# A change to a kernel

A Trainium2 kernel in raw Bass. Each change is traced through the code before it is run; then its result is given, and at the end why.

## The inputs

From the reference program:

~~~python
D_MODEL = 1024
BATCH = 1
SEQ = 512
DEPTH = 2
DEC_BATCH = 8
DEC_SEQ = 1
PAST_LEN = 4096
PAGE_SIZE = 128
GLA_HEADS = 4
GLA_DK = 48
GLA_DV = 96
GLA_LOWRANK = 16
GLA_TAU = 16.0
RET_HEADS = 4
RET_DK = 48
RET_DV = 96
ROPE_BASE = 10000.0
HGRN_HEADS = 4
HGRN_DK = 64
HGRN_DV = 64
MIX_WIDTH = GLA_HEADS * GLA_DV + RET_HEADS * RET_DV + HGRN_HEADS * HGRN_DV
IN_SIZES = (GLA_HEADS * GLA_DK, GLA_HEADS * GLA_DK, GLA_HEADS * GLA_DV, GLA_HEADS * GLA_DV, GLA_LOWRANK,
            RET_HEADS * RET_DK, RET_HEADS * RET_DK, RET_HEADS * RET_DV, RET_HEADS * RET_DV,
            HGRN_HEADS * HGRN_DK, HGRN_HEADS * HGRN_DK, HGRN_HEADS * HGRN_DV, HGRN_HEADS * HGRN_DV)
N_IN = sum(IN_SIZES)
CHUNK = 64
PEER_HEADS = 8
PEER_DQ = 256
N_KEYS = 128
N_EXPERTS = N_KEYS * N_KEYS
PEER_TOPK = 16
PEER_BLOCK = 128
PLE_DIM = 256
ALPHA = (2 * DEPTH) ** 0.25
BETA = (8 * DEPTH) ** -0.25
NORM_EPS = 1e-5
kernel_name = 'hymba_gla_retnet_hgrn2_peer_step'
~~~

The reference program's inputs, by name, type and shape:

~~~text
x_prompt: float32 [1, 512, 1024]
x_sample: float32 [8, 1, 1024]
p_prompt: float32 [2, 1, 512, 256]
p_sample: float32 [2, 8, 1, 256]
state_gla: float32 [2, 8, 4, 48, 96]
state_ret: float32 [2, 8, 4, 48, 96]
state_hgrn: float32 [2, 8, 4, 64, 64]
w_in: float32 [2, 1024, 3344]
gla_w_gate: float32 [2, 16, 192]
gla_b_gate: float32 [2, 192]
gla_norm: float32 [2, 4, 96]
ret_norm: float32 [2, 4, 96]
hgrn_lb_logits: float32 [2, 256]
hgrn_norm: float32 [2, 4, 64]
w_out: float32 [2, 1024, 1024]
ln1_g: float32 [2, 1024]
ln1_b: float32 [2, 1024]
ln2_g: float32 [2, 1024]
ln2_b: float32 [2, 1024]
peer_w_q: float32 [2, 1024, 2048]
peer_subkeys: float32 [2, 8, 2, 128, 128]
peer_u: float32 [2, 16384, 1024]
peer_v: float32 [2, 16384, 1024]
ple_proj: float32 [2, 256, 1024]
ple_gate: float32 [2, 1024, 1024]
~~~

## The kernel

This version passes the check below. Parts that the changes do not touch are left out, as marked.

~~~python
import concourse.bass as bass
from concourse import mybir
from contextlib import ExitStack
D, T, NP, NS = 1024, 520, 512, 8
KT = D // 128
HP, HT = 256, 264
CH = 16
NC = HP // CH
CT = 128 // CH
DEPTH = 2
ALPHA = (2 * DEPTH) ** 0.25
EPS = 1e-5
PH, TOPK, NKEY = 8, 16, 128
SLOTS = PH * TOPK
NEXP = NKEY * NKEY
STEPS4 = 4
WID = [128, 128, 128, 128, 8]
TILES = [[0, 1], [2, 3, 4]]
WIDTH = [HP, HT]
RU, RV = 6, 6
LAG = 24
AHEAD = 1
DV = [96, 96, 64, 64, 96, 96]
VCOL = [0, 192, 768, 896, 384, 576]
SEQ = [4, 5, 0, 1, 2, 3]
STEPS = [[0, 1], [2, 3], [4, 5, 6, 7], [8, 9, 10, 11], [12, 13, 14, 15], []]
HEADS = {4: [4, 5], 5: [6, 7], 0: [0, 1], 1: [2, 3], 2: [8], 3: [9]}
ORDER = [s for f in SEQ for s in HEADS[f]]
ZGATE = {4: 12, 5: 14, 6: 13, 7: 15, 0: 0, 1: 4, 2: 1, 3: 5, 8: 2, 9: 8}
EARLY, LATE = [5, 6, 7, 8], [0, 1, 2, 3, 4, 9]
FEATURES = ["hf0", "hf1", "glr", "hq0", "hq1", "gk0", "gk1", "gq0", "gq1", "rq0", "rq1", "rk0", "rk1"]
ZSLOT = {"hf0": 2, "hf1": 3, "hq0": 10, "hq1": 11, "gk0": 4, "gk1": 5, "gq0": 8, "gq1": 9,
         "rq0": 12, "rq1": 13, "rk0": 14, "rk1": 15}
ROTATED = [[0], [1], [2, 3], []]
SLOTW, WSLOT = 3, 2560
I_V, I_GATE, I_WOUT, I_Q, I_PG, ITEMS = 7, 11, 16, 20, 32, 36
CONSTS = {}
_at = 0
for _n, _w in (("ident", 128), ("perm", 128), ("onesg", 96), ("onesh", 128), ("dmat", 512), ("cos", 520),
               ("sin", 520), ("chunkmask", HT), ("mask16", 8), ("causal", 256), ("rqdec", 256),
               ("rkdec", 256), ("headsel", 62), ("g128", 2), ("gam", 2), ("eye8", 64), ("eps", 1),
               ("iota", 16)):
    CONSTS[_n] = (_at, _w)
    _at += _w
NCONST = _at
NSMALL = 268
def item_width(i):
    if I_WOUT <= i < I_Q or i >= I_PG:
        return WSLOT
    return 512 if I_Q <= i < I_PG and (i - I_Q) % 3 == 2 else 2048
ROWS = []
FIRST = {}
STEP_AT = []
# ... lines 54 to 61 left out
NROW = len(ROWS)
STEP_AT.append(NROW)
NTICK = NROW + LAG + 1
def ends_group(v):
    if not 0 <= v < NROW:
        return None
    kind, g, j = ROWS[v]
    return g if kind == "b" and j == SLOTS - 1 else None
BLOCK_ROWS = [v for v in range(NROW) if ROWS[v][0] == "b"]
SCALED_NO = {v: k + 1 for k, v in enumerate(BLOCK_ROWS)}
def groups_before(v):
    return len({r[:2] for r in ROWS[:v]})
def tile_of(g):
    return (g // 2 % 2) * 2 + g % 2
EMBED = {0: ("e0", 0, 0, [0, 1]), 1: ("e1", 0, 1, [2, 3, 4]), 2: ("e2", 1, 0, [0, 1]),
         3: ("e3", 1, 1, [2, 4]), 4: ("e4", 1, 1, [3])}
BEFORE = [[], [0], [1], [2]]
MIXED = [1, 2, 3, None]
AFTER = [[], [], [], [3]]
LN_NO, X1_NO, X2_NO, X_NO = {}, {}, {}, {}
def _number():
    def mixer(s):
        for n in TILES[s % 2]:
            LN_NO["m", s, n] = len(LN_NO) + 1
            X1_NO[s, n] = len(X1_NO) + 1
    def embedding(e):
        for n in EMBED[e][3]:
            LN_NO["e", e, n] = len(LN_NO) + 1
            X2_NO[e, n] = len(X2_NO) + 1
        for n in EMBED[e][3]:
            X_NO[e, n] = len(X_NO) + 1
# ... lines 93 to 102 left out
def gate_no(e, c, n):
    tiles = EMBED[e][3]
    return 4 * (X_NO[e, tiles[0]] - 1) + c * len(tiles) + tiles.index(n)
def embedded(e, n):
    return gate_no(e, 3, n) + 1
SOURCE = {2: 0, 3: 1}
LNP_NO = {("m", 0): 1, ("m", 1): 2, ("e", 0): 3, ("m", 2): 4, ("e", 1): 5, ("m", 3): 6, ("e", 2): 7, ("e", 3): 7,
          ("e", 4): 7}
FOLLOW = {"z": [("zd", 1)], "rot": [("rotd", 1)], "sc": [("sp", 1), ("lw", 1), ("px", 2)], "b": [("kt", 1), ("ky", 2), ("dl", 3)],
# ... lines 112 to 129 left out
        before = HEADS[SEQ[i - 1]] if i else []
# ... lines 131 to 144 left out
def embedding_stages(e):
    tiles = EMBED[e][3]
    out = [(("ln2", e, n), 4.0) for n in tiles]
    out += [(("n2", e, n), 4.0) for n in tiles]
    out += [(("x2t", e, n), 4.0) for n in tiles]
    out += [(("pg", e, c, n), 4.4 if n < 4 else 3.0) for c in range(4) for n in tiles]
    return out
TICK = {}
SPREAD, SEARCHED = 256, 68
TURNED = SEARCHED + 36
def _spread(stages, first, last):
    total = sum(w for _, w in stages)
    at = 0.0
    for key, w in stages:
        TICK[key] = first + int(at / total * (last - first))
        for name, ticks in FOLLOW.get(key[0], []):
            TICK[(name,) + key[1:]] = TICK[key] + ticks
        at += w
def _cut(stages, key):
    at = [k for k, _ in stages].index(key)
    return stages[:at], stages[at:]
# ... lines 166 to 189 left out
SEARCH = {}
def _searches(g, ticks):
    for i in range(PH * 4):
        SEARCH.setdefault(ticks[i], []).append((g, i // 4, i % 4))
SEARCHED_FIRST = 2
# ... lines 195 to 209 left out
SAMPLE_TURN = {}
# ... lines 211 to 221 left out
SIGNALS = """sigm_ready abs_ready log1p_ready hdiff_ready hlog_ready b_ready dec_ready eq_ready ek_ready kq_ready
# ... lines 223 to 226 left out
DMASIGNALS = "consts_loaded small_loaded lnp_loaded pt_loaded ss_loaded ss_stored y_stored".split()
def build(nc, x_in, wstream, ptab, small, lnp, lblog, st_in, consts, utab, vtab, y_out, st_p, st_s):
    fp32, i32, u32 = mybir.dt.float32, mybir.dt.int32, mybir.dt.uint32
    ALU = mybir.AluOpType
    ACT = mybir.ActivationFunctionType
    AX = mybir.AxisListType
    ctx = ExitStack()
    with ctx:
        def sb(name, *shape, dt=fp32):
            return ctx.enter_context(nc.sbuf_tensor(name, list(shape), dt))
        X = sb("X", 128, 5, D)
        XT = sb("XT", 128, KT, HT)
        C = sb("C", 128, NCONST)
        WR = sb("WR", 128, SLOTW, WSLOT)
        SM = sb("SM", 128, NSMALL)
        LB = sb("LB", 128, 16)
        ST = sb("ST", 128, 5, 16)
        GU = sb("GU", 128, RU, D)
        GV = sb("GV", 128, RV, D)
        YT = sb("YT", 128, D)
        R = sb("R", 128, 16272)
        def view(at, *dims):
            n = 1
            for d in dims:
                n *= d
            v = R[:, at:at + n]
            if len(dims) == 1:
                return v
            names = "abcde"[:len(dims)]
            return v.rearrange(f"p ({' '.join(names)}) -> p {' '.join(names)}",
                               **{names[i]: dims[i] for i in range(1, len(dims))})
        Z = view(0, 16, HT)
        OT = view(4224, 10, HT)
        V = view(6864, 3, D)
        P = view(9936, 2, 4, NC, CH)
        S = view(11984, NC, 96)
        T1 = view(9936, 4, HT)
        T2 = view(10992, 4, HT)
        ROT = view(12100, HT)
        KM = view(13520, 2, CT, 128)
        SCT = view(15568, 2, 2, 128)
        SR = view(16080, 2, 96)
        VS = slice(32, 32 + NS)
        KMS = X[VS, 4, :].rearrange("p (c d) -> p c d", c=NS)
        SCROWS = slice(64, 64 + 2 * CH)
        SCCOPY = X[SCROWS, 4, 0:HP]
        QT = view(0, 8, HT)
        SC = [view(4224, 2 * PH * NKEY), view(13520, 2 * PH * NKEY)]
        LNP = view(6864, 2, D)
        PT = view(9936, 2, HT)
        SS = sb("SS", 128, NS, 96)
        RS = sb("RS", 128, HT)
        DEC = sb("DEC", 128, 4, NC + NS)
        CAR = sb("CAR", 128, 6, 96)
        FIN = sb("FIN", 128, 2, 96)
        SG = view(12400, 2, 256)
        SCS = view(12912, 2, 2 * NKEY)
        EQT = sb("EQT", 128, 2, TOPK, TOPK)
        CAND = EQT[:, 0]
        VV = sb("VV", 128, 2, TOPK)
        II = sb("II", 128, 2, TOPK, dt=u32)
        IF = sb("IF", 128, 2, TOPK)
        BEST = sb("BEST", 128, TOPK)
        CI = sb("CI", 128, TOPK, dt=u32)
        CAB = sb("CAB", 128, 2, TOPK, dt=u32)
        ABF = sb("ABF", 128, 2, TOPK)
        SEL = sb("SEL", 128, 2, TOPK)
        EF = sb("EF", 128, TOPK)
        SUM = sb("SUM", 128, 2)
        IDX = sb("IDX", 128, 3, SLOTS, dt=i32)
        GATE = sb("GATE", 128, 3, SLOTS)
        SCORE = sb("SCORE", 128, 2, SLOTS)
        WGT = sb("WGT", 128, 2, SLOTS)
        EFS = sb("EFS", 128, 2, TOPK)
        GQ = sb("GQ", 128, 2, TOPK)
        SQS = sb("SQS", 128, 2, 2)
        IDXS = sb("IDXS", 128, NS, dt=i32)
        GATES = sb("GATES", 128, NS)
        SSH = sb("SSH", 128, 2, NS)
        SSC = sb("SSC", 128, NS)
        WS = sb("WS", 128, NS)
        WS8 = sb("WS8", 128, NS, NS)
        A = [ctx.enter_context(nc.psum_tensor(f"A{i}", [128, 512], fp32)) for i in range(3)]
        DB = [ctx.enter_context(nc.psum_tensor(f"D{i}", [128, 512], fp32)) for i in range(2)]
        SCP = ctx.enter_context(nc.psum_tensor("SCP", [128, 512], fp32))
        Y = ctx.enter_context(nc.psum_tensor("Y", [128, D], fp32))
        BANKS = {"A": A, "D": DB}
        SCSUM = SCP[SCROWS, 0:HP].rearrange("p (c j) -> p c j", j=CH)
        SCB = sb("SCB", 128, 2, CH, 2)
        sems = {n: ctx.enter_context(nc.semaphore(n)) for n in SIGNALS + DMASIGNALS}
        full = {r: ctx.enter_context(nc.semaphore(f"{r}_full")) for r in "AD"}
        free = {r: ctx.enter_context(nc.semaphore(f"{r}_free")) for r in "AD"}
        w_loaded = [ctx.enter_context(nc.semaphore(f"w_loaded{i}")) for i in range(SLOTW)]
        u_fetched = [ctx.enter_context(nc.semaphore(f"u_fetched{i}")) for i in range(RU)]
        v_fetched = [ctx.enter_context(nc.semaphore(f"v_fetched{i}")) for i in range(RV)]
        s_stored = [ctx.enter_context(nc.semaphore(f"s_stored{i}")) for i in range(2)]
        block = ctx.enter_context(nc.Block())
        def const(name, rows=128):
            at, n = CONSTS[name]
            return C[0:rows, at:at + n]
        ident = const("ident")
        iota16 = const("iota")
        JOB, COUNT = {}, {"A": 0, "D": 0}
        ITEM, LAST_USE = {}, []
        def wait_full(eng, *name):
            ring, j = JOB[name]
            eng.wait_ge(full[ring], j + 1)
            return BANKS[ring][j % len(BANKS[ring])]
        def wait_emptied(eng, *name):
            ring, j = JOB[name]
            eng.wait_ge(free[ring], j + 1)
        DRAINED = {"A": 0, "D": 0}
        def next_drained(ring, j):
            assert j == DRAINED[ring], (ring, j)
            DRAINED[ring] += 1
        def roots(s):
            if s in (1, 3):
                return Z[:, 8 + s // 2, :]
            return OT[:, 8, :] if s in (5, 7) else RS
        def quarter(step):
            return step // 4, 3 - step % 4
        def oplace(f, h):
            if f in (2, 3):
                return 8 + f - 2, h * 64, 64
            return (2 * f + h if f < 2 else 4 + 2 * (f - 4) + h), 0, 96
        def vcols(f, h):
            return slice(VCOL[f] + h * DV[f], VCOL[f] + (h + 1) * DV[f])
        def value_rows(n):
            return VS if n == 4 else slice(0, 128)
        def heads_before(i):
            return HEADS[SEQ[i - 1]] if i else []
        def gates_in(i):
            return heads_before(i) + (HEADS[SEQ[5]] if i == 5 else [])
        class Paced:
            def __init__(self, stages):
                self.stages = stages
                self.key = next(stages, None)
            def run(self, tick=None):
                while self.key is not None and (tick is None or TICK[self.key] <= tick):
                    self.key = next(self.stages, None)
        def beside(mixer, embedding):
            yield from mixer(0)
            for s in range(STEPS4):
                for e in BEFORE[s]:
                    yield from embedding(e)
                if MIXED[s] is not None:
                    yield from mixer(MIXED[s])
                for e in AFTER[s]:
                    yield from embedding(e)
        @block.tensor
        def _(pe):
            def bank(ring, *name):
                j = COUNT[ring]
                JOB[name] = (ring, j)
                COUNT[ring] = j + 1
                n = len(BANKS[ring])
                if j >= n:
                    pe.wait_ge(free[ring], j - n + 1)
                return BANKS[ring][j % n]
            def done(last, *name):
                last.then_inc(full[JOB[name][0]], 1)
            def weights(*name):
                i = ITEM[name] = len(LAST_USE)
                LAST_USE.append(None)
                pe.wait_ge(w_loaded[i % SLOTW], 16 * (i // SLOTW + 1))
                return WR[:, i % SLOTW, :]
            def last_use(item, *name):
                LAST_USE[ITEM[item]] = name
            def turn(kind, s, n, at, rings):
                w = WID[n]
                for kg in range(2):
                    b = bank(rings[kg], kind, s, n, kg)
                    for k in range(4):
                        last = nc.tensor.transpose(b[:, k * w:(k + 1) * w],
                                                   X[0:w, n, (4 * kg + k) * 128:(4 * kg + k + 1) * 128],
                                                   ident[0:w, 0:w])
                    done(last, kind, s, n, kg)
# ... lines 404 to 406 left out
                def project(wt, c, *name):
                    wv = wt[:, 0:2048].rearrange("p (k n) -> p k n", k=KT)
                    b = bank("A", *name)
                    for k in range(KT):
                        last = nc.tensor.matmul(b[:, 0:w], wv[:, k, c * 128:(c + 1) * 128], XT[:, k, 0:w],
                                                start=(k == 0), stop=(k == KT - 1))
                    done(last, *name)
# ... lines 414 to 465 left out
                def mean_squares(hd):
                    rows = 96 if hd < 8 else 128
                    pe.wait_ge(sems["sq_ready"], 10 * s + ORDER.index(hd) + 1)
                    b = bank("A", "ms", s, hd)
                    done(nc.tensor.matmul(b[0:rows, 0:w], const("onesg" if hd < 8 else "onesh", rows),
                                          roots(hd)[0:rows, 0:w], start=True, stop=True), "ms", s, hd)
# ... lines 472 to 687 left out
            def accumulate(v):
# ... lines 689 to 698 left out
                else:
                    if j == 0:
                        pe.wait_ge(sems["sample_w"], g + 1)
                    pe.wait_ge(v_fetched[v % RV], 16 * (v // RV + 1))
                    for half in range(2):
                        c = slice(half * 512, (half + 1) * 512)
# ... lines 705 to 707 left out
            def turn_back(g):
                for half, copied in enumerate(("yt_act", "yt_dve")):
                    pe.wait_ge(sems[copied], g + 1)
                    for k in range(4 * half, 4 * half + 4):
                        c = slice(k * 128, (k + 1) * 128)
                        last = nc.tensor.transpose(Y[:, c], YT[:, c], ident)
                last.then_inc(sems["y_back"], 1)
# ... lines 715 to 746 left out
        def _(sp):
# ... lines 748 to 752 left out
            def item(L, i, *name):
                at = ITEM[name]
                if at >= SLOTW:
                    wait_full(sp, *LAST_USE[at - SLOTW])
                n = item_width(i)
                sp.dma_start(WR[:, at % SLOTW, 0:n], wstream[L, i, :, 0:n]).then_inc(w_loaded[at % SLOTW], 16)
            def norm(L, which):
                for j in range(2):
                    sp.dma_start(LNP[:, j, :], lnp[L, 2 * which + j:2 * which + j + 1, :].to_broadcast([128, D])) \
                        .then_inc(sems["lnp_loaded"], 16)
# ... lines 763 to 779 left out
                def new_states(i):
                    f = SEQ[i]
                    wait_emptied(sp, "dls", s, f, 1)
                    sp.dma_start(st_s[L, f], SS[:, :, :]).then_inc(sems["ss_stored"], 16)
                    if i < 5:
                        wait_full(sp, "os", s, f, 1)
                        sp.wait_ge(sems["ss_stored"], 16 * (6 * L + i + 1))
                        sp.dma_start(SS[:, :, :], st_in[L, SEQ[i + 1]]).then_inc(sems["ss_loaded"], 16)
                    sp.wait_ge(sems["s_ready"], 6 * s + i + 1)
                    sp.dma_start(st_p[L, f], FIN[:, i % 2, :]).then_inc(s_stored[i % 2], 16)
# ... lines 790 to 806 left out
            def embedding(e):
                for c in range(4):
                    item(EMBED[e][1], I_PG + c, "pg", e, c)
            def norm_of_embedding(e, after):
                _, L, hf, _ = EMBED[e]
                sp.wait_ge(sems["x1_ready"], X1_NO[after, TILES[after % 2][-1]])
                norm(L, 1)
                sp.dma_start(PT[:, :, 0:WIDTH[hf]], ptab[L, :, :, hf * HP:hf * HP + WIDTH[hf]]) \
                    .then_inc(sems["pt_loaded"], 16)
            def outputs(e):
                for n in EMBED[e][3]:
                    sp.wait_ge(sems["sg_used"], embedded(e, n))
                    w = WID[n]
                    sp.dma_start(y_out[n * 128:n * 128 + w], X[0:w, n, :]).then_inc(sems["y_stored"], 16)
# ... lines 821 to 830 left out
            wait_full(sp, "pp", 2, 3, 1)
            sp.dma_start(PT[:, :, :], ptab[1, :, :, HP:T]).then_inc(sems["pt_loaded"], 16)
            outputs(2)
            embedding(3)
# ... lines 835 to 842 left out
        def _(pool):
# ... lines 844 to 846 left out
                def squares(hd):
                    rows, t = 96 if hd < 8 else 128, ORDER.index(hd)
                    if (t or s) and roots(hd) is RS:
                        pool.wait_ge(sems["on_scaled"], 10 * s + t)
                    if 4 <= hd < 8:
                        wait_emptied(pool, "mu", s, hd)
                    nc.gpsimd.tensor_tensor(roots(hd)[0:rows, 0:w], OT[0:rows, hd, 0:w], OT[0:rows, hd, 0:w],
                                            ALU.mult).then_inc(sems["sq_ready"], 1)
                def gated(hd):
                    rows = 96 if hd < 8 else 128
                    pool.wait_ge(sems["on_scaled"], 10 * s + ORDER.index(hd) + 1)
                    wait_emptied(pool, "g", s, hd)
                    nc.gpsimd.tensor_tensor(OT[0:rows, hd, 0:w], OT[0:rows, hd, 0:w], Z[0:rows, ZGATE[hd], 0:w],
                                            ALU.mult).then_inc(sems["on_ready"], 1)
# ... lines 861 to 876 left out
            def embedding(e):
                yield from ()
            def fetch(ring, table, fetched, places, i):
                kind, g, j = ROWS[i]
                idx = IDX[:, g % 3, j:j + 1] if kind == "b" else IDXS[:, j:j + 1]
                pool.indirect_dma_start(ring[:, i % places, :], None, table,
                                        bass.IndirectOffsetOnAxis(ap=idx, axis=0)).then_inc(fetched[i % places], 16)
            def fetch_u(i):
                kind, g, j = ROWS[i]
                if kind == "b" and j % TOPK == 0:
                    pool.wait_ge(sems["idx_ready"], PH * g + j // TOPK + 1)
                if kind == "s" and j == 0:
                    pool.wait_ge(sems["sample_idx"], g + 1)
                if i >= RU:
                    pool.wait_ge(sems["u_used"], i - RU + 1)
                fetch(GU, utab, u_fetched, RU, i)
            def fetch_v(i):
                if i >= RV:
                    pool.wait_ge(sems["v_used"], i - RV + 1)
                fetch(GV, vtab, v_fetched, RV, i)
            pool.wait_ge(sems["consts_loaded"], 64)
# ... lines 898 to 908 left out
        def _(act):
            def emptied(ins, *name):
                next_drained(*JOB[name])
                ins.then_inc(free[JOB[name][0]], 1)
            def from_turn(kind, s, n, l, kg):
                w = WID[n]
                b = wait_full(act, kind, s, n, kg)
                emptied(nc.scalar.activation(XT[:, 4 * kg:4 * kg + 4, l * 128:l * 128 + w],
                                             b[:, 0:4 * w].rearrange("p (k t) -> p k t", k=4), ACT.Copy),
                        kind, s, n, kg)
            def rstd(no, n):
                w = WID[n]
                act.wait_ge(sems["mv_ready"], no)
                nc.scalar.activation(ST[0:w, n, 14:15], ST[0:w, n, 13:14], ACT.Ln, bias=const("eps", w))
                act.drain()
                nc.scalar.activation(ST[0:w, n, 15:16], ST[0:w, n, 14:15], ACT.Exp, scale=-0.5) \
                    .then_inc(sems["rstd_ready"], 1)
            def mixer(s):
# ... lines 927 to 942 left out
                def value(i, l):
                    rows = value_rows(tiles[l])
                    b = wait_full(act, "v", s, i, l)
                    emptied(nc.scalar.activation(V[rows, l, i * 256:(i + 1) * 256], b[rows, 0:256], ACT.Copy),
                            "v", s, i, l)
# ... lines 948 to 975 left out
                def pexp(step):
                    wd = 4 * quarter(step)[1] + 4
                    act.wait_ge(sems["min_ready"], 16 * s + step + 1)
                    p = P[:, step % 2, :, :, 0:wd]
                    nc.scalar.activation(p, p, ACT.Exp).then_inc(sems["pexp_ready"], 1)
                def head_norms(heads):
                    for hd in heads:
                        rows, r = 96 if hd < 8 else 128, roots(hd)
                        b = wait_full(act, "ms", s, hd)
                        emptied(nc.scalar.activation(r[0:rows, 0:w], b[0:rows, 0:w], ACT.Ln,
                                                     bias=const("eps", rows)), "ms", s, hd)
                    act.drain()
                    for hd in heads:
                        rows, r = 96 if hd < 8 else 128, roots(hd)
                        nc.scalar.activation(r[0:rows, 0:w], r[0:rows, 0:w], ACT.Exp, scale=-0.5) \
                            .then_inc(sems["rms_ready"], 1)
                def output(kind, f, h):
                    c0, c1 = (HP, HT) if kind == "os" else (0, HP)
                    at, r0, rows = oplace(f, h)
                    b = wait_full(act, kind, s, f, h)
                    emptied(nc.scalar.activation(OT[r0:r0 + rows, at, c0:c1], b[r0:r0 + rows, 0:c1 - c0], ACT.Copy),
                            kind, s, f, h)
# ... lines 998 to 1001 left out
                for i, f in enumerate(SEQ):
# ... lines 1003 to 1030 left out
                    if 1 <= i < 5:
# ... lines 1032 to 1035 left out
                        elif s:
                            wait_full(act, "turn", s - 1, 3)
                        nc.scalar.activation(SCCOPY, SCP[SCROWS, 0:HP], ACT.Copy).then_inc(sems["sc_copied"], 1)
                    head_norms(heads_before(i))
                    yield "os", s, i
# ... lines 1041 to 1066 left out
                def scores(c):
                    for l in range(2):
                        b = wait_full(act, "s", s, c, l)
                        emptied(nc.scalar.activation(SC[l][:, c * 512:(c + 1) * 512], b[:, :], ACT.Copy),
                                "s", s, c, l)
                    if hf:
                        b = wait_full(act, "s", s, c, 2)
                        for hh in range(2):
                            r = slice(32 * ((2 * c + hh) % 4), 32 * ((2 * c + hh) % 4) + NS)
                            last = nc.scalar.activation(SCS[r, c // 2, :], b[r, 0:256], ACT.Copy)
                        emptied(last, "s", s, c, 2)
# ... lines 1078 to 1103 left out
            def scale(v):
                kind, g, j = ROWS[v]
                if kind != "b":
                    return
                if j % TOPK == 0:
                    act.wait_ge(sems["w_ready"], PH * g + j // TOPK + 1)
                act.wait_ge(v_fetched[v % RV], 16 * (v // RV + 1))
                row = GV[:, v % RV, :]
                nc.scalar.activation(row, row, ACT.Copy, scale=WGT[:, g % 2, j:j + 1]).then_inc(sems["v_scaled"], 1)
            def copy_sum(g, v):
                act.wait_ge(sems["v_used"], v + 1)
                nc.scalar.activation(YT[:, 0:512], Y[:, 0:512], ACT.Copy).then_inc(sems["yt_act"], 1)
            def exps(t):
                for what in SEARCH.get(t - 3, []):
                    if what[0] == "s":
                        if what[3] == 3:
                            L, grp = what[1:3]
                            act.wait_ge(sems["sample_found"], 2 * L + grp + 1)
                            nc.scalar.activation(GQ[:, grp, :], GQ[:, grp, :], ACT.Exp) \
                                .then_inc(sems["sample_gate"], 1)
                    elif what[2] == 3:
                        gate(what[0], what[1])
            def gate(g, h):
                act.wait_ge(sems["idx_ready"], PH * g + h + 1)
                p = GATE[:, g % 3, h * TOPK:(h + 1) * TOPK]
                nc.scalar.activation(p, p, ACT.Exp).then_inc(sems["gate_ready"], 1)
            def gelus(t):
                if 2 <= t <= NROW + 1:
                    kind, g, j = ROWS[t - 2]
                    if kind == "b" and j % TOPK == TOPK - 1:
                        act.wait_ge(sems["u_used"], t - 1)
                        c = slice(j + 1 - TOPK, j + 1)
                        nc.scalar.activation(WGT[:, g % 2, c], SCORE[:, g % 2, c], ACT.Gelu) \
                            .then_inc(sems["gelu_ready"], 1)
                    if kind == "s" and j == NS - 1:
                        act.wait_ge(sems["u_used"], t - 1)
                        nc.scalar.activation(WS[:, :], SSC[:, :], ACT.Gelu).then_inc(sems["sample_gelu"], 1)
            act.wait_ge(sems["consts_loaded"], 64)
            act.wait_ge(sems["small_init"], 1)
# ... lines 1143 to 1159 left out
        def _(dve):
            def emptied(ins, *name):
                next_drained(*JOB[name])
                ins.then_inc(free[JOB[name][0]], 1)
            def from_turn(kind, s, n, l):
                w = WID[n]
                b = wait_full(dve, kind, s, n, 1)
                emptied(nc.vector.tensor_copy(XT[:, 4:8, l * 128:l * 128 + w],
                                              b[:, 0:4 * w].rearrange("p (k t) -> p k t", k=4)), kind, s, n, 1)
            def statistics(n):
                w = WID[n]
                for j in range(2):
                    nc.vector.bn_stats(ST[0:w, n, 6 * j:6 * j + 6], X[0:w, n, j * 512:(j + 1) * 512])
                dve.drain()
                nc.vector.bn_aggr(ST[0:w, n, 12:14], ST[0:w, n, 0:12].rearrange("p (a b) -> p a b", a=2)) \
                    .then_inc(sems["mv_ready"], 1)
            def normalize(n, no, signal):
                w = WID[n]
                dve.wait_ge(sems["rstd_ready"], no)
                x = X[0:w, n, :]
                nc.vector.tensor_scalar(x, x, ST[0:w, n, 12:13], ST[0:w, n, 15:16], ALU.subtract, ALU.mult)
                dve.drain()
                nc.vector.tensor_tensor(x, x, LNP[0:w, 0, :], ALU.mult)
                dve.drain()
                nc.vector.tensor_tensor(x, x, LNP[0:w, 1, :], ALU.add).then_inc(sems[signal], 1)
            def mixer(s):
                L, hf = divmod(s, 2)
                w, tiles = WIDTH[hf], TILES[hf]
                if hf == 0:
# ... lines 1189 to 1193 left out
                    nc.vector.tensor_scalar(LB[:, 6:8], LB[:, 4:6], 2.0 ** -63, None, ALU.max)
                    nc.vector.tensor_scalar(LB[:, 8:10], LB[:, 4:6], -1.0, 1.0, ALU.mult, ALU.add)
                    dve.drain()
                    nc.vector.tensor_scalar(LB[:, 8:10], LB[:, 8:10], 2.0 ** -63, None, ALU.max)
# ... lines 1198 to 1202 left out
                for g in range(2):
                    b = wait_full(dve, "ga", s, g)
                    emptied(nc.vector.tensor_scalar(Z[:, g, 0:w], b[:, 0:w], SM[:, g:g + 1], None, ALU.add),
                            "ga", s, g)
                def rotate(r):
                    scale = 1.0 if r < 2 else 48 ** -0.5
                    c = slice(hf * HP, hf * HP + w)
                    z = Z[:, 12 + r, 0:w]
                    b = wait_full(dve, "rot", s, r)
                    emptied(nc.vector.scalar_tensor_tensor(out=ROT[:, 0:w], in0=b[:, 0:w], scalar=scale,
                                                           in1=const("sin")[:, c], op0=ALU.mult, op1=ALU.mult),
                            "rot", s, r)
                    nc.vector.scalar_tensor_tensor(out=z, in0=z, scalar=scale, in1=const("cos")[:, c],
                                                   op0=ALU.mult, op1=ALU.mult)
                    dve.drain()
                    nc.vector.tensor_tensor(z, z, ROT[:, 0:w], ALU.add)
                    dve.drain()
                yield "v", s, 0, 0
# ... lines 1221 to 1236 left out
                for h in range(2):
                    nc.vector.tensor_scalar(Z[:, 2 + h, 0:w], Z[:, 2 + h, 0:w], LB[:, 12 + h:13 + h], None, ALU.add)
                dve.drain()
                for h in range(2):
# ... lines 1241 to 1243 left out
                                               in1=T1[:, 0:2, 0:w], op0=ALU.mult, op1=ALU.max) \
                    .then_inc(sems["hdiff_ready"], 1)
                yield "rotd", s, 1
                rotate(1)
                yield "v", s, 2, 0
                dve.wait_ge(sems["hlog_ready"], s + 1)
                for h in range(2):
                    nc.vector.scalar_tensor_tensor(out=Z[:, 2 + h, 0:w], in0=Z[:, 2 + h, 0:w],
                                                   scalar=LB[:, 10 + h:11 + h], in1=T2[:, h, 0:w],
                                                   op0=ALU.max, op1=ALU.add)
                dve.drain()
                for f in range(4):
                    last = nc.vector.tensor_tensor_scan(Z[:, f, 0:w], const("chunkmask")[:, 0:w], Z[:, f, 0:w], 0.0,
                                                        ALU.mult, ALU.add)
                last.then_inc(sems["b_ready"], 1)
                yield "rotd", s, 2
                for r in ROTATED[2]:
                    rotate(r)
                dve.drain().then_inc(sems["z_ready"], 1)
                def each(z, at, wd):
                    return z.rearrange("p (c i) -> p i c", i=CH)[:, at:at + 4, :].unsqueeze(3) \
                        .to_broadcast([128, 4, NC, wd])
                def among(z, wd):
                    return z.rearrange("p (c j) -> p c j", j=CH)[:, :, 0:wd].unsqueeze(1) \
                        .to_broadcast([128, 4, NC, wd])
                def low(step):
                    f, iq = quarter(step)
# ... lines 1271 to 1273 left out
                    dve.drain()
                    b = Z[:, f, 0:HP]
                    nc.vector.tensor_tensor(P[:, step % 2, :, :, 0:wd], each(b, at, wd), among(b, wd), ALU.subtract)
                    dve.drain()
                    m = const("causal").rearrange("p (i j) -> p i j", j=CH)
                    p = P[:, step % 2, :, :, at:wd]
                    last = nc.vector.tensor_tensor(
                        p, p, m[:, at:wd, at:wd].unsqueeze(2).to_broadcast([128, 4, NC, 4]), ALU.min)
                    last.then_inc(sems["min_ready"], 1)
                def products(step):
                    f, iq = quarter(step)
                    wd = 4 * iq + 4
                    dve.wait_ge(sems["pexp_ready"], 16 * s + step + 1)
                    p = P[:, step % 2, :, :, 0:wd]
                    nc.vector.tensor_tensor(p, p, among(Z[:, 4 + f, 0:HP], wd), ALU.mult)
                    dve.drain()
                    last = nc.vector.tensor_tensor(p, p, each(Z[:, 8 + f, 0:HP], 4 * iq, wd), ALU.mult)
                    last.then_inc(sems["p_ready"], 1)
                def build_scores(step):
                    products(step)
                    if step < 15:
                        yield "lw", s, step
                        low(step + 1)
                def keys(i, f):
                    mask = const("mask16")
                    b = wait_full(dve, "kt", s, f)
                    if f < 4:
                        for n in range(2):
                            last = nc.vector.tensor_tensor(
                                KM[:, n], b[:, n * 128:(n + 1) * 128].unsqueeze(1).to_broadcast([128, CT, 128]),
                                mask.unsqueeze(2).to_broadcast([128, CT, 128]), ALU.mult)
                            if n == 0:
                                last.then_inc(sems["km_ready"], 1)
# ... lines 1307 to 1310 left out
                    if hf:
                        b = wait_full(dve, "kts", s, f)
                        emptied(nc.vector.tensor_tensor(
                            KMS, b[VS, 0:128].unsqueeze(1).to_broadcast([NS, NS, 128]),
                            ident[VS, VS].unsqueeze(2).to_broadcast([NS, NS, 128]), ALU.mult), "kts", s, f)
                def sample_states(i, f):
                    dve.wait_ge(sems["ss_loaded"], 16 * (6 * L + i + 1))
                    if f < 4:
                        nc.vector.tensor_tensor(SS[:, :, 0:DV[f]], SS[:, :, 0:DV[f]],
                                                DEC[:, f, NC:NC + NS].unsqueeze(2).to_broadcast([128, NS, DV[f]]),
                                                ALU.mult)
                    else:
                        nc.vector.tensor_scalar(SS[:, :, :], SS[:, :, :], const("gam")[:, f - 4:f - 3], None,
                                                ALU.mult)
                    dve.drain()
                    for half in range(2):
                        b = wait_full(dve, "dls", s, f, half)
                        ss = SS[:, 4 * half:4 * half + 4, 0:DV[f]]
                        emptied(nc.vector.tensor_tensor(
                            ss, ss, b[:, 0:384].rearrange("p (c v) -> p c v", c=4)[:, :, 0:DV[f]], ALU.add),
                            "dls", s, f, half)
                def states(i, f):
# ... lines 1333 to 1350 left out
                def head_norm(hd):
                    rows = 96 if hd < 8 else 128
                    o = OT[0:rows, hd, 0:w]
                    dve.wait_ge(sems["rms_ready"], 10 * s + ORDER.index(hd) + 1)
                    nc.vector.scalar_tensor_tensor(out=o, in0=o, scalar=SM[0:rows, 2 + hd:3 + hd],
                                                   in1=roots(hd)[0:rows, 0:w], op0=ALU.mult, op1=ALU.mult) \
                        .then_inc(sems["on_scaled"], 1)
# ... lines 1358 to 1458 left out
            def embedding(e):
# ... lines 1460 to 1469 left out
                for c in range(4):
                    for n in tiles:
# ... lines 1472 to 1478 left out
                        dve.drain()
                        nc.vector.tensor_tensor(X[0:w, n, cc], X[0:w, n, cc], sg, ALU.add) \
                            .then_inc(sems["sg_used"], 1)
            def best8(src, vals, inds, strike):
                dve.drain()
                for a, v in zip(src, vals):
                    nc.vector.max(v, a)
                dve.drain()
                for a, v, i in zip(src, vals, inds):
                    last = nc.vector.max_index(i, v, a)
                if strike:
                    dve.drain()
                    for a, v in zip(src, vals):
                        last = nc.vector.match_replace(a, v, a, -3.0e38)
                return last
            def top(src, part, gates, place):
                if part < 2:
                    c = slice(part * 8, part * 8 + 8)
                    return best8([src[:, k * NKEY:(k + 1) * NKEY] for k in range(2)], [VV[:, k, c] for k in range(2)],
                                 [II[:, k, c] for k in range(2)], part == 0)
                if part == 2:
                    dve.drain()
                    nc.vector.tensor_copy(IF[:, :, :], II[:, :, :])
                    nc.vector.tensor_tensor(CAND[:, :, :], VV[:, 0, :].unsqueeze(2).to_broadcast([128, 16, 16]),
                                            VV[:, 1, :].unsqueeze(1).to_broadcast([128, 16, 16]), ALU.add)
                    cand = CAND[:, :, :].rearrange("p a b -> p (a b)")
                    for c in (slice(0, 8), slice(8, 16)):
# ... lines 1506 to 1512 left out
                nc.vector.tensor_copy(ABF[:, :, :], CAB[:, :, :])
                dve.drain()
                for k in range(2):
                    nc.vector.tensor_tensor(EQT[:, k], ABF[:, k].unsqueeze(2).to_broadcast([128, 16, 16]),
                                            iota16.unsqueeze(1).to_broadcast([128, 16, 16]), ALU.is_equal)
                dve.drain()
                for k in range(2):
                    nc.vector.tensor_tensor(EQT[:, k], EQT[:, k],
                                            IF[:, k, :].unsqueeze(1).to_broadcast([128, 16, 16]), ALU.mult)
                dve.drain()
                nc.vector.tensor_reduce(SEL[:, :, :], EQT[:, :, :, :], AX.X, ALU.add)
                dve.drain()
                nc.vector.scalar_tensor_tensor(out=EF[:, :], in0=SEL[:, 0], scalar=float(NKEY), in1=SEL[:, 1],
                                               op0=ALU.mult, op1=ALU.add)
                dve.drain()
                out, base = place
                return nc.vector.tensor_scalar(out, EF[:, :], float(base), None, ALU.add)
            def search(g, h, part):
                if part == 0:
                    wait_emptied(dve, "s", g // 2, h // 2, g % 2)
                c = slice(h * TOPK, (h + 1) * TOPK)
                last = top(SC[g % 2][:, h * 2 * NKEY:(h + 1) * 2 * NKEY], part, GATE[:, g % 3, c],
                           (IDX[:, g % 3, c], g // 4 * NEXP))
                if part == 1:
                    last.then_inc(sems["top_read"], 1)
                if part == 3:
                    last.then_inc(sems["idx_ready"], 1)
            def search_samples(L, grp, part):
                if part == 0:
                    wait_emptied(dve, "s", 2 * L + 1, 2 * grp + 1, 2)
                last = top(SCS[:, grp, :], part, GQ[:, grp, :], (EFS[:, grp, :], L * NEXP))
                if part == 3:
                    last.then_inc(sems["sample_found"], 1)
            def sample_weights(L):
                dve.wait_ge(sems["sample_gate"], 2 * L + 2)
                nc.vector.tensor_reduce(SQS[:, 0, :], GQ[:, :, :], AX.X, ALU.add)
                dve.drain()
                nc.vector.reciprocal(SQS[:, 1, :], SQS[:, 0, :])
                dve.drain()
                nc.vector.tensor_tensor(GQ[:, :, :], GQ[:, :, :], SQS[:, 1, :].unsqueeze(2).to_broadcast([128, 2, TOPK]),
                                        ALU.mult).then_inc(sems["sample_known"], 1)
            def sample_turned(L):
                b = wait_full(dve, "et", L)
                nc.vector.tensor_copy(IDXS[:, :], b[:, 0:NS]).then_inc(sems["sample_idx"], 1)
                emptied(nc.vector.tensor_copy(GATES[:, :], b[:, NS:2 * NS]), "et", L)
            def dot(t):
                kind, g, j = ROWS[t]
                u = GU[:, t % RU, :]
                dve.wait_ge(u_fetched[t % RU], 16 * (t // RU + 1))
                if kind == "b":
                    nc.vector.scalar_tensor_tensor(out=u, in0=u, scalar=1.0, in1=X[:, tile_of(g), :], op0=ALU.mult,
# ... lines 1564 to 1572 left out
                dve.drain()
                nc.vector.tensor_tensor(SSC[:, j:j + 1], SSH[:, 0, j:j + 1], SSH[:, 1, j:j + 1], ALU.add) \
                    .then_inc(sems["u_used"], 1)
            def weigh(t):
                if not 4 <= t < NROW + 4:
                    return
                kind, g, j = ROWS[t - 4]
                if kind == "b" and j % TOPK == TOPK - 1:
                    c = slice(j + 1 - TOPK, j + 1)
                    gates, wgt = GATE[:, g % 3, c], WGT[:, g % 2, c]
                    no = PH * g + j // TOPK + 1
                    dve.wait_ge(sems["gate_ready"], no)
                    nc.vector.tensor_reduce(SUM[:, 0:1], gates, AX.X, ALU.add)
                    dve.drain()
                    nc.vector.reciprocal(SUM[:, 1:2], SUM[:, 0:1])
                    dve.drain()
                    dve.wait_ge(sems["gelu_ready"], no)
                    nc.vector.scalar_tensor_tensor(out=wgt, in0=gates, scalar=SUM[:, 1:2], in1=wgt, op0=ALU.mult,
                                                   op1=ALU.mult).then_inc(sems["w_ready"], 1)
                if kind == "s" and j == NS - 1:
                    dve.wait_ge(sems["sample_gelu"], g + 1)
                    nc.vector.tensor_tensor(WS[:, :], WS[:, :], GATES[:, :], ALU.mult)
                    dve.drain()
                    nc.vector.tensor_tensor(WS8[:, :, :], WS[:, :].unsqueeze(2).to_broadcast([128, NS, NS]),
                                            const("eye8").rearrange("p (a b) -> p a b", a=8), ALU.mult) \
                        .then_inc(sems["sample_w"], 1)
            def copy_sum(g, v):
                dve.wait_ge(sems["v_used"], v + 1)
                nc.vector.tensor_copy(YT[:, 512:1024], Y[:, 512:1024]).then_inc(sems["yt_dve"], 1)
            def add_experts(g):
                dve.wait_ge(sems["y_back"], g + 1)
                x = X[:, tile_of(g), :]
                nc.vector.scalar_tensor_tensor(out=x, in0=x, scalar=ALPHA, in1=Y[:, :], op0=ALU.mult, op1=ALU.add) \
                    .then_inc(sems["y_read"], 1)
            def add_sample_experts(v):
                dve.wait_ge(sems["v_used"], v + 1)
                x = X[0:NS, 4, :]
                nc.vector.scalar_tensor_tensor(out=x, in0=x, scalar=ALPHA, in1=Y[0:NS, :], op0=ALU.mult, op1=ALU.add) \
                    .then_inc(sems["y_read"], 1)
            dve.wait_ge(sems["consts_loaded"], 64)
            nc.vector.tensor_tensor(LB[:, 4:6], LB[:, 0:2], LB[:, 2:4], ALU.max)
            dve.drain()
            nc.vector.tensor_tensor(LB[:, 0:2], LB[:, 0:2], LB[:, 4:6], ALU.subtract)
            nc.vector.tensor_tensor(LB[:, 2:4], LB[:, 2:4], LB[:, 4:6], ALU.subtract).then_inc(sems["small_init"], 1)
            dve.wait_ge(sems["small_init"], 2)
            nc.vector.tensor_tensor(LB[:, 4:6], LB[:, 0:2], LB[:, 2:4], ALU.add)
            dve.drain()
            nc.vector.reciprocal(LB[:, 6:8], LB[:, 4:6])
            dve.drain()
            nc.vector.tensor_tensor(LB[:, 14:16], LB[:, 2:4], LB[:, 6:8], ALU.mult)
            nc.vector.memset(LB[:, 4:6], 0.0)
            nc.vector.memset(SCS[:, :, :], 0.0)
            nc.vector.memset(FIN[:, :, :], 0.0)
            work = Paced(beside(mixer, embedding))
            work.run(-1)
            for h in range(SEARCHED_FIRST):
                for part in range(4):
                    search(0, h, part)
            for t in range(NTICK):
                if t < NROW:
                    dot(t)
                ended = ends_group(t - 1 - LAG)
                if ended is not None:
                    add_experts(ended)
                ended = ends_group(t - LAG)
                if ended is not None:
# ... lines 1639 to 1655 left out
def kernel(x_prompt, x_sample, p_prompt, p_sample, state_gla, state_ret, state_hgrn,
           w_in, gla_w_gate, gla_b_gate, gla_norm, ret_norm, hgrn_lb_logits, hgrn_norm, w_out,
           ln1_g, ln1_b, ln2_g, ln2_b, peer_w_q, peer_subkeys, peer_u, peer_v, ple_proj, ple_gate):
    import numpy as np
    import concourse.bacc as bacc
    from concourse.bass_utils import run_bass_kernel_spmd
    f32 = np.float32
    cols = {n: np.zeros((128, w), f32) for n, (_, w) in CONSTS.items()}
    p = np.arange(128)
    cols["ident"][:] = np.eye(128)
    cols["onesg"][:96] = f32(1 / 96)
    cols["onesh"][:] = (p[:, None] // 64 == p[None] // 64) / 64
    cols["headsel"][:, 30:32] = p[:, None] // 64 == np.arange(2)
    cols["mask16"][:] = p[:, None] // CH == np.arange(CT)
    cols["causal"][:] = np.where(np.arange(CH)[:, None] >= np.arange(CH)[None], 0.0, -1e30).reshape(1, -1)
    cols["eye8"][:] = np.eye(8).reshape(1, 64)
    cols["eps"][:] = EPS
    cols["iota"][:] = np.arange(16)
    t = np.arange(T)
    cols["chunkmask"][:] = (t[:HT] < HP) & (t[:HT] % CH != 0)
    inv = (f32(1) / (f32(10000.0) ** (np.arange(0, 48, 2, dtype=f32) / f32(48)))).astype(f32)
    pos = np.where(t < NP, t, 4096).astype(f32)
    ang = pos[None, :] * inv[:, None]
    gamma = np.log1p(-np.exp2(-5.0 - np.arange(4)))
    for h in range(2):
        for i in range(24):
            a, b = 64 * h + i, 64 * h + 24 + i
            cols["perm"][a, b] = cols["perm"][b, a] = 1
            cols["cos"][a] = cols["cos"][b] = np.cos(ang[i])
            cols["sin"][a], cols["sin"][b] = -np.sin(ang[i]), np.sin(ang[i])
    i = np.arange(128)
    for h in range(4):
        f, rows = h // 2, slice(64 * (h % 2), 64 * (h % 2) + 64)
        dist = i[None, :] - i[:, None]
        cols["dmat"][:, h * 128:(h + 1) * 128] = np.where(dist >= 0, np.exp(gamma[h] * np.maximum(dist, 0)), 0)
        cols["rqdec"][rows, f * 128:(f + 1) * 128] = np.exp(gamma[h] * (i + 1))
        cols["rkdec"][rows, f * 128:(f + 1) * 128] = np.exp(gamma[h] * (127 - i))
        cols["g128"][rows, f] = np.exp(gamma[h] * 128)
        cols["gam"][rows, f] = np.exp(gamma[h])
    consts = np.concatenate(list(cols.values()), axis=1)
    def arr(a):
        return np.ascontiguousarray(a)
    w_in, w_out = arr(w_in), arr(w_out)
    def pairs(at, width, f):
        out = np.zeros((DEPTH, D, 128), f32)
        for h in range(2):
            o = at + (2 * f + h) * width
            out[:, :, 64 * h:64 * h + width] = w_in[:, :, o:o + width]
        return out
    def wide(at, width, count):
        out = np.zeros((DEPTH, D, 128), f32)
        out[:, :, :width] = w_in[:, :, at:at + width]
        return out
# ... lines 1709 to 1719 left out
    def put(first, m):
        n = m.shape[2] // 256
        v = m.reshape(DEPTH, KT, 128, n, 256).transpose(0, 3, 2, 1, 4)
        ws[:, first:first + n, :, :2048] = v.reshape(DEPTH, n, 128, 2048)
    put(0, feat)
    put(I_V, vals)
# ... lines 1726 to 1728 left out
    put(I_PG, arr(ple_gate))
    sub = arr(peer_subkeys).reshape(DEPTH, 4, 4, 128, 128).transpose(0, 1, 4, 2, 3)
    for c in range(4):
        ws[:, I_Q + 3 * c + 2, :, :512] = sub[:, c].reshape(DEPTH, 128, 512)
    proj = arr(ple_proj).reshape(DEPTH, 2, 128, 4, 256).transpose(0, 3, 2, 1, 4)
    ws[:, I_PG:I_PG + 4, :, 2048:] = proj.reshape(DEPTH, 4, 128, 512)
    pt = np.concatenate([arr(p_prompt).reshape(DEPTH, NP, 256), arr(p_sample).reshape(DEPTH, NS, 256)], axis=1)
    pt = arr(pt.transpose(0, 2, 1).reshape(DEPTH, 2, 128, T).transpose(0, 2, 1, 3))
    wo = np.zeros((DEPTH, 128, 10, D), f32)
    for h in range(8):
        wo[:, :96, h] = w_out[:, 96 * h:96 * h + 96]
    wo[:, :, 8], wo[:, :, 9] = w_out[:, 768:896], w_out[:, 896:1024]
    wo = wo.reshape(DEPTH, 128, 10, 4, 256).transpose(0, 3, 1, 2, 4)
    ws[:, I_WOUT:I_WOUT + 4] = wo.reshape(DEPTH, 4, 128, WSLOT)
    small = np.zeros((DEPTH, 128, NSMALL), f32)
    for f in range(2):
# ... lines 1745 to 1765 left out
    args = [nc.dram_tensor(f"in_{n}", a.shape, fp32, kind="ExternalInput").ap() for n, a in arrays.items()]
    args += [nc.dram_tensor(f"out_{n}", s, fp32, kind="ExternalOutput").ap() for n, s in outs.items()]
# ... lines 1768 to 1770 left out
    def heads(st, f0, dk, dv):
        return np.stack([st[:, f0 + h // 2, 64 * (h % 2):64 * (h % 2) + dk, ..., :dv] for h in range(4)], axis=2)
# ... lines 1773 to 1778 left out
~~~

## The check

Each version is built for the chip and then run in the instruction-level simulator with its race detector on. The run must end, and the outputs must be finite and agree with the reference within bounds. A version can fail by a data race, a semaphore race, a deadlock, NaN or inf, wrong values, a read of memory that it has not written, or a refusal by the build. The simulator fills memory that was never written with NaN and refuses most reads of bytes that still belong to an earlier tile. The race detector takes semaphore waits and drains, with what follows from them, as order. Queue order serves between TensorE's matmuls and transposes, except in the row-tile case below; on another engine it does not order a compute instruction's write after an earlier compute instruction's read, whatever the distance. It also counts as data races, when nothing orders them, two engines on one PSUM bank and 32-partition quadrant, reads included; two matmuls from different row tiles of one tiling mode into one bank and quadrant; and two Pool instructions in which different Q7 cores both read or both write the same 16 partitions, the cores being counted from each operand's start partition. A wait on an engine's compute instruction covers its earlier compute instructions. Most reads of SBUF or PSUM bytes last written under another tensor's name are refused, padding included.

## Change 1, to the kernel above

~~~diff
--- before.py
+++ after.py
@@ -17,7 +17,7 @@
 WID = [128, 128, 128, 128, 8]
 TILES = [[0, 1], [2, 3, 4]]
 WIDTH = [HP, HT]
-RU, RV = 6, 6
+RU, RV = 6, 7
 LAG = 24
 AHEAD = 1
 DV = [96, 96, 64, 64, 96, 96]
@@ -38,7 +38,7 @@
 _at = 0
 for _n, _w in (("ident", 128), ("perm", 128), ("onesg", 96), ("onesh", 128), ("dmat", 512), ("cos", 520),
                ("sin", 520), ("chunkmask", HT), ("mask16", 8), ("causal", 256), ("rqdec", 256),
-               ("rkdec", 256), ("headsel", 62), ("g128", 2), ("gam", 2), ("eye8", 64), ("eps", 1),
+               ("rkdec", 256), ("headsel", 62), ("g128", 2), ("gam", 2), ("eps", 1),
                ("iota", 16)):
     CONSTS[_n] = (_at, _w)
     _at += _w
@@ -1593,8 +1593,7 @@
                     dve.wait_ge(sems["sample_gelu"], g + 1)
                     nc.vector.tensor_tensor(WS[:, :], WS[:, :], GATES[:, :], ALU.mult)
                     dve.drain()
-                    nc.vector.tensor_tensor(WS8[:, :, :], WS[:, :].unsqueeze(2).to_broadcast([128, NS, NS]),
-                                            const("eye8").rearrange("p (a b) -> p a b", a=8), ALU.mult) \
+                    nc.vector.tensor_copy(WS8[:, :, :].rearrange("p a b -> p (a b)")[:, 0:NS * NS:NS + 1], WS[:, :]) \
                         .then_inc(sems["sample_w"], 1)
             def copy_sum(g, v):
                 dve.wait_ge(sems["v_used"], v + 1)
@@ -1623,6 +1622,7 @@
             nc.vector.memset(LB[:, 4:6], 0.0)
             nc.vector.memset(SCS[:, :, :], 0.0)
             nc.vector.memset(FIN[:, :, :], 0.0)
+            nc.vector.memset(WS8[:, :, :], 0.0)
             work = Paced(beside(mixer, embedding))
             work.run(-1)
             for h in range(SEARCHED_FIRST):
@@ -1668,7 +1668,6 @@
     cols["headsel"][:, 30:32] = p[:, None] // 64 == np.arange(2)
     cols["mask16"][:] = p[:, None] // CH == np.arange(CT)
     cols["causal"][:] = np.where(np.arange(CH)[:, None] >= np.arange(CH)[None], 0.0, -1e30).reshape(1, -1)
-    cols["eye8"][:] = np.eye(8).reshape(1, 64)
     cols["eps"][:] = EPS
     cols["iota"][:] = np.arange(16)
     t = np.arange(T)
~~~

### Trace

1. The diff, hunk by hunk.
- `RU, RV = 6, 7`: GV grows from 6 to 7 rows of D, `v_fetched` from 6 to 7 semaphores, and every `% RV`, `// RV` and `- RV` moves.
- CONSTS loses `("eye8", 64)`: the offsets of `eps` and `iota` fall by 64, as does NCONST.
- `weigh`: a multiply by `eye8` becomes a strided `tensor_copy` of WS into WS8, still incrementing `sample_w`.
- DVE start: a new `memset` of WS8.
- Host: `cols["eye8"]` is no longer filled.

2. Space, in fp32 elements per partition after the change. NCONST was 3219 and is now 3155.
- X 5120, XT 2112, C 3155, WR 7680, SM 268, LB 16 and ST 80 make 18431.
- GU 6144, GV 7168, YT 1024 and R 16272 bring 49039.
- SS 768, RS 264, DEC 96, CAR 576 and FIN 192 bring 50935; EQT 512 brings 51447.
- VV, II and IF add 96, BEST and CI 32, CAB, ABF and SEL 96, EF 16, SUM 2: 51689.
- IDX, GATE, SCORE and WGT add 1280: 52969.
- EFS 32, GQ 32, SQS 4, IDXS 8, GATES 8, SSH 16, SSC 8, WS 8, WS8 64 and SCB 64 add 244: 53213.

That is 212852 bytes. The Trainium skill's SBUF page gives 224 KiB less 16 KiB of descriptor scratch, about 208 KiB, or 212992 bytes. The margin is 140 bytes. With `eye8` kept the sum would be 213108, which is over.

3. Could padding eat 140 bytes? If each tensor is rounded to 32 bytes, C (12620) gains 20, SM (1072) gains 16, SUM (8) gains 24 and SQS (16) gains 16. That is 76, giving 212928, still inside by 64. The other sizes are multiples of 32. The Trainium skill does not state the allocator's rounding, so coarser rounding stays a small risk.

4. Are the consts consistent? `const` reads CONSTS, and the host concatenates `cols`, built from that same CONSTS. `eps` now starts at 3138 and `iota` at 3139 on both sides. The printed uses of `eye8` are all removed: the fill and the multiply. Whether the consts load uses a literal column is in omitted lines.

5. The V ring by hand, old places 6, new 7. Rows 0 to 6 fill slots 0 to 6 without a wait. Row 7 goes to slot 0 after `pool.wait_ge(sems["v_used"], i - RV + 1)`, that is 1, so row 0 has been consumed. Row 100 uses slot 2 and waits for 94, which covers rows 0 to 93; the slot's previous row is 93. The last row, NROW-1, waits for NROW-7, which covers its predecessor NROW-8. The wait guards exactly the row displaced.

6. Do the readers agree? `scale`, for block rows, and `accumulate`, for sample rows, wait on `v_fetched[v % RV]` at `16 * (v // RV + 1)`. Row 7 needs 32 on slot 0; row 100 needs 16*15 = 240 on slot 2, where rows 2, 9, ..., 100 are 15 fetches. Only one fetch per semaphore is in flight, because the next waits until the previous row has been used. No count of partial increments can mix.

7. Can Pool deadlock? The `v_used` wait for a given row is one lower than before, so it is met no later. An omitted Pool loop might choose its rows from RV; at most that issues a V fetch one row sooner, against a LAG of 24 behind the U rows whose `idx_ready` wait comes first. Its exact lines are left out. Earlier index reads do not lengthen the life of an IDX slot.

8. Does the new copy write the right elements? Flattened WS8 has 64 columns; `0:64:9` selects 0, 9, 18, 27, 36, 45, 54, 63, eight elements, matching WS [128, 8]. Element 9a is WS8[p, a, a], the old `WS[a] * eye[a, a]`. The partitions stay on dim 0 and the later step is inside the row. Both are fp32 in SBUF, so the copy is legal on VectorE.

9. Who writes the other 56 columns? `nc.vector.memset(WS8[:, :, :], 0.0)`, before any tick. No printed line writes them afterwards, so both layers find zeros. WS8 is its own tensor, not a view of R.

10. Is the memset ordered before the copy and the matmuls? The copy follows `dve.drain()`, which also covers the write of WS. PE waits `pe.wait_ge(sems["sample_w"], g + 1)` at j == 0, and that increment on the copy covers the earlier memset.

11. Does the second layer's copy overwrite WS8 while PE reads it? The first sample group ends with `add_sample_experts`, which waits on `v_used` at v + 1, past all its matmuls, on DVE. Its call is in the omitted loop, but LAG is 24 and the next sample group is whole blocks of 128-slot rows later; the diagonal is a subset of what the removed multiply wrote at that point.

12. Weighing: the ring arithmetic and WS8 contents both hold. The riskiest new access is the seventh GV row, closed for reuse by the `v_used` wait and for space by the `eye8` removal, with only 140 bytes to spare. No fault found; the forecast is a pass, with allocator rounding as the main doubt.

Verdict before the run: it passes the check (chance of passing: 85 in 100).

### Result

The version was refused by the build.

~~~text
AssertionError: ran out of SBUF while allocating tensor SCB (dt.float32[128, 2, 16, 2]); need 256B, have 160B (base=229184, top=229344)
  line 1767, in kernel: build(nc, *args)
  line 315, in build: SCB = sb("SCB", 128, 2, CH, 2)
  line 236, in sb: return ctx.enter_context(nc.sbuf_tensor(name, list(shape), dt))
~~~

## Trying a fix

The build stops at `SCB`: 256 B are needed per partition and 160 B remain between base 229184 and top 229344, so 96 B are missing. `RU, RV = 6, 7` adds one row of D to `GV`, 4096 B, and dropping `eye8` returns only 256 B. The printed tensors before `SCB` sum to 212596 B; with the 16384 B of descriptor scratch that is 228980, and the base lies 204 B higher, so steps 2 and 3 counted too little overhead. A repair must free at least 96 B without shrinking the ring. `SEL` takes 128 B, and its shape and dtype are those of `ABF`. `ABF` is last read by the `is_equal` pair, and two drains precede the reduce into `SEL`. Letting `SEL` name `ABF` keeps every printed use unchanged and does not depend on rounding.

~~~diff
--- before.py
+++ after.py
@@ -291,5 +291,5 @@
         CAB = sb("CAB", 128, 2, TOPK, dt=u32)
         ABF = sb("ABF", 128, 2, TOPK)
-        SEL = sb("SEL", 128, 2, TOPK)
+        SEL = ABF
         EF = sb("EF", 128, TOPK)
         SUM = sb("SUM", 128, 2)
~~~

The base before `SCB` should fall by 128 to 229056, and 256 more ends at 229312, 32 B under the top. The new risk is reuse inside `top`: the drain after the `EF` write orders the reads of `SEL` before the next search rewrites `ABF`, and all of it runs on VectorE. Left-out lines 1506 to 1512 likely do not need both values at once. The V ring and the `WS8` diagonal have not yet been run, but their waits hold, so a pass is likely. Chance of passing: 88 in 100.

The patched version passed the check.

The run confirms that freeing 128 bytes lets the build finish and that the shared tensor stays race-free with right values; the patched version was not run on a chip. It cures the shortage, adds no order and gives up nothing of the change, only a separate buffer for `SEL`. `SEL = IF` would likely serve too, since a drain follows the last read of `IF`. The forecast's word on lines 1506 to 1512 was a guess at left-out code.

## Why change 1 failed

The deciding rule is the builder's own space limit: all SBUF tensors, with what the builder reserves, must end at or below the top that it reports. The skill's approximate figure only estimates that limit. Before the change the ring had one row of `GV` fewer, which left ample room even with `eye8` in place. The top itself lies 32 bytes below 224 KiB. Rounding each printed tensor to 32 bytes would explain 76 bytes of the excess in the base; the other 128 are likely a reserve of the builder, for which the printed code does not account.

On a chip. The build refuses this version, so no program exists and nothing reaches a chip.

The trace in hindsight. Step 2 went wrong, and step 3 let it stand. Step 2 took "about 208 KiB, or 212992 bytes" as an exact limit, although the Trainium skill's SBUF page marks that figure as approximate. The element sum of 53213 is right. With the 32-byte rounding of step 3, which fits the reported base but is not proven by it, the total is 212928 bytes, 64 under the assumed limit. By that count only 212832 bytes were available, 160 fewer than assumed.

Step 3 named only coarser rounding as a risk and did not ask whether the builder holds bytes of its own. Step 12 then went back to "only 140 bytes to spare" after step 3 had cut that to 64. What was in view beforehand was the size of the margin against a limit stated with an approximation sign. That called for a much lower chance of passing than 85. The ring counts in steps 5 and 6 recount correctly, and the patched version passed with the seventh row and the strided copy in place.

To carry over. When a change spends nearly all of SBUF, round each tensor to 32 bytes and do not treat the skill's approximate 208 KiB as exact: by that count 160 bytes of it were not available here, so a margin of 64 bytes was a refusal.
